# A change to a kernel

A Trainium2 kernel in Tile for eight cores. Each change is traced through the code before it is run; then its result is given, and at the end why.

## The inputs

From the reference program:

~~~python
D_MODEL = 1024
BATCH = 1
SEQ = 1024
DEPTH = 1
CTX_LEN = 256
GRID_W = 64
RG_WIDTH = D_MODEL
RG_HEADS = 8
RG_HEAD_DIM = RG_WIDTH // RG_HEADS
RG_C = 8.0
CONV_WIDTH = 4
CONV_PAD_LO = 1
S5_WIDTH = D_MODEL
S5_GROUP = 16
S5_GROUPS = S5_WIDTH // S5_GROUP
S5_STATE = 64
DT_MIN = 1e-3
DT_MAX = 1e-1
MIX_WIDTH = RG_WIDTH + S5_WIDTH
IN_WIDTH = 2 * RG_WIDTH + S5_WIDTH
D_FF = 4 * D_MODEL
N_MOD = 6
DEEPNORM_ALPHA = (2.0 * DEPTH) ** 0.25
DEEPNORM_BETA = (8.0 * DEPTH) ** -0.25
LN_EPS = 1e-5
kernel_name = 'hybrid_rglru_s5_deepnorm_prefix_dit'
~~~

The reference program's inputs, by name, type and shape, before any split over the cores:

~~~text
x: bfloat16 [1, 1024, 1024]
c: bfloat16 [1, 1024]
ctx: bfloat16 [1, 256, 1024]
c_ctx: bfloat16 [1024]
ada_w: bfloat16 [1, 1024, 6144]
ada_b: bfloat16 [1, 6144]
ln1_g: bfloat16 [1, 1024]
ln1_b: bfloat16 [1, 1024]
w_in: bfloat16 [1, 1024, 3072]
conv_w: bfloat16 [1, 4, 1024]
conv_b: bfloat16 [1, 1024]
rg_lambda: bfloat16 [1, 2, 1024]
rg_wa: bfloat16 [1, 2, 8, 128, 128]
rg_ba: bfloat16 [1, 2, 1024]
rg_wi: bfloat16 [1, 2, 8, 128, 128]
rg_bi: bfloat16 [1, 2, 1024]
s5_a_re: bfloat16 [1, 2, 64, 64]
s5_a_im: bfloat16 [1, 2, 64, 64]
s5_log_dt: bfloat16 [1, 2, 64]
s5_b_re: bfloat16 [1, 2, 64, 64, 16]
s5_b_im: bfloat16 [1, 2, 64, 64, 16]
s5_c_re: bfloat16 [1, 2, 64, 16, 64]
s5_c_im: bfloat16 [1, 2, 64, 16, 64]
s5_d: bfloat16 [1, 1024]
s5_glu_w: bfloat16 [1, 1024, 1024]
s5_glu_b: bfloat16 [1, 1024]
w_out: bfloat16 [1, 2048, 1024]
b_out: bfloat16 [1, 1024]
ln2_g: bfloat16 [1, 1024]
ln2_b: bfloat16 [1, 1024]
mlp_w1: bfloat16 [1, 1024, 4096]
mlp_b1: bfloat16 [1, 4096]
mlp_w2: bfloat16 [1, 4096, 1024]
mlp_b2: bfloat16 [1, 1024]
~~~

## The kernel

This version passes the check below. Parts that the changes do not touch are left out, as marked.

~~~python
import math
import numpy as np
import ml_dtypes
from concourse import mybir
import concourse.bass as bass
from concourse.libnrt import PhysicalAddress, logical_to_physical_core_id, get_dma_mask_from_physical
BF = mybir.dt.bfloat16
F32 = mybir.dt.float32
ACT = mybir.ActivationFunctionType
ALU = mybir.AluOpType
DEP = mybir.DependencyInfo(mybir.DependencyClass.Sync, mybir.DependencyReason.DATA)
ORD = mybir.DependencyInfo(mybir.DependencyClass.NoSync, mybir.DependencyReason.DATA)
G8 = [list(range(8))]
ALPHA = 2.0 ** 0.25
EPS = 1e-5
MAGIC = 1.5 * 2.0 ** 23
TWO_PI = 2.0 * math.pi
SIN_SCALE = TWO_PI * (1.0 - 3e-7)
CORES = ("core_a", "core_b", "hbm")
def input_shard_spec():
    s4 = (None, None, CORES, None)
    s5 = (None, None, CORES, None, None)
# ... lines 23 to 44 left out
class Peer:
    def __init__(self, src, dst):
        self.to = dict(pid=dst.pnc, routing_id=dst.rid, dma_engine_mask=get_dma_mask_from_physical(src.phys, dst.phys))
        self.inc = bin(self.to["dma_engine_mask"]).count("1")
def rank_pa(arm, rank):
    phys = logical_to_physical_core_id(arm.logical - arm.logical % 8 + rank, arm.node_id_4)
    return PhysicalAddress.from_phys(phys % 128, node_id=arm.node_id_4)
def constants():
    q = np.arange(8)
    expo = np.zeros((128, 33), np.float32)
    for par in range(2):
        expo[:64, par * 8:par * 8 + 8] = 15 - 2 * q - par
        expo[64:, par * 8:par * 8 + 8] = 2 * q + par
        expo[:64, 16 + par * 8:24 + par * 8] = 2 * q + 1 + par
        expo[64:, 16 + par * 8:24 + par * 8] = 16 - 2 * q - par
    cidx = np.broadcast_to(np.arange(80, dtype=np.float32), (128, 80))
    m16 = (np.arange(128)[:, None] % 16 == np.arange(16)[None, :]).astype(np.float32)
    return np.ascontiguousarray(np.concatenate([expo, cidx, m16], axis=1))
def kernel(tc, ins, outs):
    nc = tc.nc
    V, S, T, P, SP = nc.vector, nc.scalar, nc.tensor, nc.gpsimd, nc.sync
    pid = nc.partition_id()
    class Stream:
        def __init__(self, eng):
            self.eng, self.last, self.bb = eng, None, None
        def behind(self, ins):
            if self.last is not None and self.bb is nc.cur_bb:
                tc.add_manual_dep(ins, self.last.name, ORD, reason="order")
            self.last, self.bb = ins, nc.cur_bb
        def __getattr__(self, name):
            fn = getattr(self.eng, name)
            def call(*a, **k):
                r = fn(*a, **k)
                self.behind(r.ins)
                return r
            return call
    V, S, T, P, SP = (Stream(e) for e in (V, S, T, P, SP))
    def tt(out, a, b, op, eng=V):
        return eng.tensor_tensor(out, a, b, op)
    def ts(out, a, s1, op0, s2=None, op1=None, eng=V):
        if op1 is None:
            return eng.tensor_scalar(out, a, s1, None, op0)
        return eng.tensor_scalar(out, a, s1, s2, op0, op1)
    def after(later, earlier):
        tc.add_manual_dep(later.ins, earlier.ins.name, DEP, reason="pace")
        return later
    with tc.sbuf_pool(name="sb", bufs=1) as pool, tc.psum_pool(name="ps", bufs=8) as psp, \
            tc.tile_pool(name="dr", bufs=1, space=bass.MemoryType.DRAM) as dp:
        glu = pool.tile([128, 8, 1024], BF, name="glu")
        wo = pool.tile([128, 8, 1024], BF, name="wo")
        xtA = pool.tile([128, 8, 64], BF, name="xtA")
        xtB = pool.tile([128, 8, 64], BF, name="xtB")
        gT = pool.tile([128, 8, 128], BF, name="gT")
        rT = pool.tile([128, 8, 128], BF, name="rT")
        front = tc.sbuf_pool(name="front", bufs=1)
        fp = front.__enter__()
        def psum(shape, dt=F32):
            t = psp.tile(shape, dt, tag="ps", name="ps")
            return t
        def r8(ap):
            return ap.rearrange("(k p) -> k p", p=128)
        def ft(shape, name, dt=BF, tag=None):
            return fp.tile(shape, dt, name=name, tag=tag or name)
        vv = ft([128, 2, 8, 16, 16], "vv", tag="C")
# ... lines 109 to 112 left out
        xallC = ft([128, 8, 8, 32], "xallC")
        win = ft([128, 8, 3, 128], "win")
        winl = ft([128, 8, 3, 128], "winl")
        tmpa = ft([128, 8, 17, 16], "tmpa", tag="B")
        wkk = ft([128, 2, 8, 144], "wkk")
        xq = ft([128, 1024], "xq", tag="xq")
        cq = ft([32, 1024], "cq")
        m1a = ft([128, 8, 4], "m1a", F32)
        m2a = pool.tile([128, 8, 4], F32, name="m2a")
        c1cm = tc.collective(replica_groups=G8, shared_outs=[t[:] for t in (xallA, xallB, xallC, m1a, rT, gT, m2a)], sems=7)
        c1 = c1cm.__enter__()
        def send(slot, tile, out, in_, **how):
            inc = c1.remote_dma_broadcast_einops(out, in_, remote_sem=c1.sems[slot], **how)
            c1.wait_inc(c1.sems[slot], inc, acquire=[tile[:]])
            P.last, P.bb = c1.last_trigger.ins, nc.cur_bb
            return c1.last_trigger
        def gather(slot, tile, out, in_):
            return send(slot, tile, out, in_, repeat="R p f -> S p R f")
        ident = pool.tile([128, 128], BF, name="ident")
# ... lines 132 to 140 left out
        wg = ft([128, 4, 128], "wg")
        ada = ins["ada_w"][0].rearrange("(k p) c -> p k c", p=128)
        wv = ins["w_in"][0].rearrange("(k p) (s c) -> p k s c", p=128, s=3)
        SP.dma_start(out=xq[:], in_=ins["x"][0])
        SP.dma_start(out=prm[:, 1], in_=ins["s5_a_im"][0].rearrange("d g p -> g d p"))
        SP.dma_start(out=ldt[:], in_=ins["s5_log_dt"][0].rearrange("d g -> g d"))
        S.dma_start(out=ident[:], in_=nc.inline_tensor(np.eye(128, dtype=ml_dtypes.bfloat16), name="eye_tab")[:, :])
        S.dma_start(out=prm[:, 0], in_=ins["s5_a_re"][0].rearrange("d g p -> g d p"))
        S.dma_start(out=rowc[0:8, :], in_=r8(ins["c"][0]))
        S.dma_start(out=rowc[8:16, :], in_=r8(ins["c_ctx"]))
        P.dma_start(out=cq[:], in_=ins["ctx"][0])
        P.dma_start(out=rowa[:], in_=r8(ins["ada_b"][0]))
        P.dma_start(out=cst[:], in_=nc.inline_tensor(constants(), name="cst_tab")[:, :])
        SP.dma_start(out=ada1[:], in_=ada[:, :, bass.ds(pid * 256, 256)])
        SP.dma_start(out=win[:, :, 2, :], in_=wv[:, :, 2, bass.ds(pid * 128, 128)])
        P.dma_start(out=rows[5:7, :], in_=ins["rg_lambda"][0])
        P.dma_start(out=rows[7:9, :], in_=ins["rg_ba"][0])
        P.dma_start(out=rows[9:11, :], in_=ins["rg_bi"][0])
        P.dma_start(out=rows[0:4, :], in_=ins["conv_w"][0])
        bz = ft([128, 2, 1152], "bz")
        rgx = ft([128, 1286], "rgx")
        kt_ = ft([128, 2, 16, 16], "kt_")
        halfpi = ft([128, 1], "halfpi", F32)
        ones = pool.tile([128, 128], BF, name="ones")
        epst = pool.tile([128, 1], F32, name="epst")
        one1 = pool.tile([1, 128], BF, name="one1")
        zeros = pool.tile([128, 512], BF, name="zeros")
        V.memset(zeros[:], 0.0)
        V.memset(bz[:], 0.0)
        for z in (slice(0, 1), slice(257, 260), slice(1284, 1286)):
            V.memset(rgx[:, z], 0.0)
        V.memset(kt_[:, 0, 15], 0.0)
        V.memset(halfpi[:], math.pi / 2)
        V.memset(ones[:], 1.0 / 1024)
        V.memset(epst[:], EPS)
        V.memset(one1[:], 1.0)
        pxa = psum([128, 8, 128], BF)
        for k in range(8):
            T.transpose(pxa[:, k, :], xq[:, k * 128:(k + 1) * 128], ident[:])
        V.tensor_copy(xtA[:], pxa[:, :, 0:64])
        ptc = psum([128, 16], BF)
        T.transpose(ptc[:], rowc[:], ident[0:16, 0:16])
        vc = ft([128, 16], "vc", F32)
        tnc = ft([128, 16], "tnc", F32)
        S.activation(tnc[:], ptc[:], ACT.Tanh, scale=0.5)
        V.tensor_copy(vc[:], ptc[:])
        S.copy(xtB[:], pxa[:, :, 64:128])
        sil = pool.tile([128, 2, 8], BF, name="sil")
        V.scalar_tensor_tensor(sil[:].rearrange("p a b -> p (a b)"), tnc[:], 1.0, vc[:], ALU.add, ALU.mult)
# ... lines 190 to 199 left out
        for i, n in enumerate(("re", "im")):
            for d in range(2):
                after(SP.dma_start(out=bb[d * 64:(d + 1) * 64, i], in_=ins["s5_b_" + n][0, d].rearrange("g p h -> p g h")), m1_op)
        after(SP.dma_start(out=win[:, :, 0, :], in_=wv[:, :, 0, bass.ds(pid * 128, 128)]), m1_op)
        for i, n in enumerate(("re", "im")):
            after(SP.dma_start(out=cc[:, i], in_=ins["s5_c_" + n][0].rearrange("d g h p -> (g h) d p")), m1_op)
        P.dma_start(out=rows[4:5, :], in_=ins["conv_b"][:, :])
        P.dma_start(out=rows[11:12, :], in_=ins["s5_d"][:, :])
# ... lines 208 to 211 left out
        for k in range(8):
            T.transpose(pxc[:, k, :], cq[:, k * 128:(k + 1) * 128], ident[0:32, 0:32])
        pta = psum([128, 48], BF)
        T.transpose(pta[:], rowa[:], ident[0:48, 0:48])
# ... lines 216 to 225 left out
        ab = pool.tile([128, 48], F32, name="ab")
# ... lines 227 to 243 left out
        S.activation(xe[:], xe[:], ACT.Exp)
        S.activation(rho, X, ACT.Exp, scale=16.0)
        S.activation(th, X, ACT.Tanh, scale=0.5)
        sne = ft([128, 8, 33], "sne", F32)
        cse = ft([128, 8, 33], "cse", F32)
        S.activation(sne[:], fe[:], ACT.Sin, scale=SIN_SCALE)
        S.activation(fe[:], fe[:], ACT.Abs)
        S.activation(siny, f1, ACT.Sin, scale=SIN_SCALE)
        S.activation(cse[:], fe[:], ACT.Sin, scale=-SIN_SCALE, bias=halfpi[:])
        S.activation(sy, f1, ACT.Sin, scale=SIN_SCALE / 2)
        def warm_pe(n):
            p = psum([128, 512])
            for _ in range(n):
                T.matmul(p[:], ident[:], zeros[:], start=True, stop=True)
        warm_pe(9)
        m1f = ft([128, 2, 16], "m1f", F32)
        tt(m1f[:].rearrange("p b (r a) -> p r a b", a=2), m1a[:].rearrange("p r (a b) -> p r a b", a=2),
           ab[:, 0:16].rearrange("p (r a) -> p r a", a=2).unsqueeze(3).to_broadcast([128, 8, 2, 2]), ALU.add)
        sc1 = ft([128, 2, 8], "sc1", F32)
        ts(sc1[:], m1f[:, :, 8:16], 1.0, ALU.add)
        xtD = ft([128, 8, 32], "xtD")
        xtE = ft([128, 8, 32], "xtE", F32)
        tt(xtE[:], xtC[:], sc1[:, 1].unsqueeze(2).to_broadcast([128, 8, 32]), ALU.mult)
        shb = ft([128, 8], "shb")
        V.tensor_copy(shb[:], m1f[:, 0, 0:8])
        tt(xtD[:], xtE[:], m1f[:, 1, 0:8].unsqueeze(2).to_broadcast([128, 8, 32]), ALU.add)
        xc_sent = gather(3, xallC, xallC[:].rearrange("p r k t -> p r (k t)"), xtD[:].rearrange("p k t -> p (k t)"))
        for k in range(8):
            ts(winl[:, k, 2], win[:, k, 2], sc1[:, 0, k:k + 1], ALU.mult)
        pw = ft([128, 2, 8, 33], "pw")
        tt(pw[:, 1], xe[:], sne[:], ALU.mult)
        tt(pw[:, 0], xe[:], cse[:], ALU.mult)
        fr = ft([128, 8, 80], "fr", F32)
        nr = ft([128, 8, 80], "nr", F32)
        tt(fr[:], f16.unsqueeze(2).to_broadcast([128, 8, 80]), cidx.unsqueeze(1).to_broadcast([128, 8, 80]), ALU.mult, eng=P)
        ts(nr[:], fr[:], MAGIC, ALU.add, MAGIC, ALU.subtract, eng=P)
        tt(fr[:], fr[:], nr[:], ALU.subtract, eng=P)
        after(SP.dma_start(out=win[:, :, 1, :], in_=wv[:, :, 1, bass.ds(pid * 128, 128)]), xc_sent)
        for d in range(2):
            SP.dma_start(out=wg[:, d], in_=ins["rg_wa"][0, d, 0])
            SP.dma_start(out=wg[:, 2 + d], in_=ins["rg_wi"][0, d, 0])
        pace = []
        def load(out, in_):
            d = SP.dma_start(out=out, in_=in_)
            after(d, pace[-4] if len(pace) >= 4 else xc_sent)
            pace.append(d)
        ada2 = ft([128, 8, 512], "ada2", tag="ada")
        for k in range(0, 8, 2):
            load(ada2[:, k:k + 2], ada[:, k:k + 2, bass.ds(pid * 512 + 2048, 512)])
        rowsb = pool.tile([72, 128], BF, name="rowsb")
        for off, n, cnt in ((0, "s5_glu_b", 8), (8, "b_out", 8), (16, "ln1_g", 8), (24, "ln1_b", 8), (32, "mlp_b2", 8), (40, "mlp_b1", 16)):
            SP.dma_start(out=rowsb[off:off + cnt, :], in_=r8(ins[n][0]))
        gv = ins["s5_glu_w"][0].rearrange("(k p) c -> p k c", p=128)
        wov = ins["w_out"][0].rearrange("(k p) c -> p k c", p=128)
        def xrhs(k, h):
            return (xallA, xallB)[h][:, :, k, :]
        bias = ft([128, 3], "bias", F32)
        s5u = ft([128, 2, 8, 80], "s5u")
        pb2, pb0 = psum([128, 1]), psum([128, 1])
        pS = [psum([128, 8, 64]) for _ in range(2)]
        for k in range(8):
            T.matmul(pS[0][:], winl[:, k, 2, :], xrhs(k, 0), start=k == 0, stop=k == 7)
        for k in range(8):
            T.matmul(pb2[:], win[:, k, 2, :], shb[:, k:k + 1], start=k == 0, stop=k == 7)
        for k in range(8):
            T.matmul(pS[1][:], winl[:, k, 2, :], xrhs(k, 1), start=k == 0, stop=k == 7)
        pcc = psum([128, 2, 128], BF)
        for i in range(2):
            T.transpose(pcc[:, i, :], cc[:, i].rearrange("q d p -> q (d p)"), ident[:])
        ptr_ = psum([128, 12], BF)
        T.transpose(ptr_[:], rows[:], ident[0:12, 0:12])
        S.copy(pxv[:, 0], pw[:, 0, :, 0:16].unsqueeze(3).to_broadcast([128, 8, 16, 16]))
        S.copy(pxv[:, 1], pw[:, 1, :, 0:16].unsqueeze(3).to_broadcast([128, 8, 16, 16]))
        px = ft([128, 2, 8, 17, 16], "px")
        for i in range(2):
            P.tensor_copy(px[:, i], pw[:, i, :, 16:33].unsqueeze(3).to_broadcast([128, 8, 17, 16]))
        tt(den, are, are, ALU.mult)
        tt(u0, aim, aim, ALU.mult)
# ... lines 322 to 348 left out
        tt(bbar[:, 1], btmp[:, 2], btmp[:, 3], ALU.add)
        V.tensor_copy(bias[:, 2:3], pb2[:])
        for k in range(8):
            ts(winl[:, k, 0], win[:, k, 0], sc1[:, 0, k:k + 1], ALU.mult)
        for k in range(8):
            T.matmul(pb0[:], win[:, k, 0, :], shb[:, k:k + 1], start=k == 0, stop=k == 7)
        pR = [psum([128, 8, 64]) for _ in range(2)]
        for h in range(2):
            for k in range(8):
                T.matmul(pR[h][:], winl[:, k, 0, :], xrhs(k, h), start=k == 0, stop=k == 7)
        pSc = psum([128, 256])
        for k in range(8):
            T.matmul(pSc[:], win[:, k, 2, :], xallC[:, :, k, :], start=k == 0, stop=k == 7)
        pRc = psum([128, 256])
        for k in range(8):
            T.matmul(pRc[:], win[:, k, 0, :], xallC[:, :, k, :], start=k == 0, stop=k == 7)
        ts(s5u[:, 1, :, 16:80], pS[1][:], bias[:, 2:3], ALU.add)
        vec = pool.tile([128, 12], F32, name="vec")
        V.tensor_copy(vec[:], ptr_[:])
        V.tensor_copy(bias[:, 0:1], pb0[:])
        def col(i):
            return vec[:, i:i + 1]
        half = ft([128, 5], "half", F32)
        ts(half[:, 0:1], col(4), 0.5, ALU.mult)
        ts(half[:, 1:5], vec[:, 7:11], 0.5, ALU.mult)
        dcw = ft([128, 4, 128], "dcw")
        for k in range(4):
            ts(dcw[:, k], ident[:], col(k), ALU.mult, 0.5, ALU.mult, eng=P)
        S.activation(s5u[:, 0, :, 16:80], pS[0][:], ACT.Identity, bias=bias[:, 2:3])
        ct = ft([128, 3, 8, 16], "ct")
        S.copy(ct[:, 0].rearrange("p g h -> p (g h)"), pcc[:, 0])
        S.activation(ct[:, 1].rearrange("p g h -> p (g h)"), pcc[:, 1], ACT.Copy, scale=-1.0)
        S.activation(ct[:, 2].rearrange("p g h -> p (g h)"), pcc[:, 0], ACT.Copy, scale=-1.0)
        rots = ft([128, 8, 80], "rots")
        rotc = ft([128, 8, 80], "rotc")
        S.activation(rots[:], fr[:], ACT.Sin, scale=SIN_SCALE)
        S.activation(fr[:], fr[:], ACT.Abs)
        S.activation(rotc[:], fr[:], ACT.Sin, scale=-SIN_SCALE, bias=halfpi[:])
        rgo = rgx[:, 260:1284].rearrange("p (r h w) -> p h r w", h=2, w=64)
        S.activation(rgo[:, 0], pR[0][:], ACT.Identity, bias=bias[:, 0:1])
        lamn = ft([128, 2], "lamn", F32)
        S.activation(lamn[:], vec[:, 5:7], ACT.Softplus, scale=-1.0)
        gdum = ft([128, 1], "gdum", F32)
        S.activation(gdum[:], lamn[:, 0:1], ACT.Gelu_apprx_tanh)
        S.copy(s5u[:, :, :, 0:16], pSc[:].rearrange("p (c q k) -> p k q c", k=2, q=8))
        S.copy(rgx[:, 1:257], pRc[:])
        vt = tmpa[:, :, 0:16]
        def bj(i):
            return bbar[:, i].unsqueeze(2).to_broadcast([128, 8, 16, 16])
        pj = [pxv[:, i] for i in range(2)]
        tt(vv[:, 0], pj[0], bj(0), ALU.mult)
        tt(vt, pj[1], bj(1), ALU.mult)
        tt(vv[:, 0], vv[:, 0], vt, ALU.subtract)
        tt(vv[:, 1], pj[0], bj(1), ALU.mult)
        ts(rgo[:, 1], pR[1][:], bias[:, 0:1], ALU.add)
        s2 = ft([128, 2], "s2", F32)
        k4 = ft([128, 2], "k4", F32)
        ts(s2[:], lamn[:], -4.0, ALU.mult)
        ts(k4[:], lamn[:], 2.0, ALU.mult)
        wy = ft([128, 2, 8, 17, 16], "wy")
        tmpc = ft([128, 8, 17, 16], "tmpc")
        def cj(i):
            return ct[:, i].unsqueeze(2).to_broadcast([128, 8, 17, 16])
        tt(wy[:, 1], pw[:, 0, :, 16:33].unsqueeze(3).to_broadcast([128, 8, 17, 16]), cj(1), ALU.mult, eng=P)
        tt(tmpc[:], pw[:, 1, :, 16:33].unsqueeze(3).to_broadcast([128, 8, 17, 16]), cj(2), ALU.mult, eng=P)
        tt(wy[:, 1], wy[:, 1], tmpc[:], ALU.add, eng=P)
        u5 = ft([128, 2, 8, 96], "u5")
        scu = dp.tile([2, 8, 16, 8, 80], BF, name="scu")
        SP.dma_start(out=scu[:].rearrange("k g h q c -> (g h) k (q c)"), in_=s5u[:].rearrange("p k q c -> p k (q c)"))
        for q in range(8):
            SP.dma_start(out=u5[q * 16:(q + 1) * 16, :, :, 0:80].rearrange("p k g c -> p (k g) c"),
                         in_=scu[:, :, :, q, :].rearrange("k g h c -> h (k g) c"))
        for k in range(8):
            load(glu[:, k], gv[:, k])
        for k in range(4):
            load(wo[:, k], wov[:, 8 + k])
        for k in range(8):
            ts(winl[:, k, 1], win[:, k, 1], sc1[:, 0, k:k + 1], ALU.mult)
        tt(wy[:, 0], px[:, 0], cj(0), ALU.mult)
        xc = ft([128, 1280], "xc", tag="cq")
        chunks = [(0, 256, 0), (256, 512, 259), (768, 512, 771)]
        for ci, (o, n, b0) in enumerate(chunks):
            p = psum([128, 512])
            for k in range(4):
                T.matmul(p[:, 0:n], dcw[:, k], rgx[:, b0 + k:b0 + k + n], start=k == 0, stop=k == 3)
            if ci == 1:
                ts(xc[:, o:o + n], p[:, 0:n], half[:, 0:1], ALU.add)
            else:
                S.activation(xc[:, o:o + n], p[:, 0:n], ACT.Identity, bias=half[:, 0:1])
        tt(vt, pj[1], bj(0), ALU.mult)
        tt(vv[:, 1], vv[:, 1], vt, ALU.add)
        tr = ft([128, 2, 1280], "tr")
        ti = ft([128, 2, 1280], "ti")
        def gate(w, dst, d):
            for (o, n, b0) in chunks:
                p = psum([128, 512])
                T.matmul(p[:, 0:n], wg[:, w + d], xc[:, o:o + n], start=True, stop=True)
                S.activation(dst[:, d, o:o + n], p[:, 0:n], ACT.Tanh, bias=half[:, 1 + w + d:2 + w + d])
        ws = ft([128, 2, 2, 8, 128], "ws", tag="W")
        def wst(i, kt):
            pw_ = psum([128, 8, 128], BF)
            for g in range(8):
                T.transpose(pw_[:, g, :], vv[:, i, g, kt * 8:kt * 8 + 8, :].rearrange("p e h -> p (e h)"), ident[:])
            (S.copy if i * kt else V.tensor_copy)(ws[:, i, kt], pw_[:])
        gate(0, tr, 0)
        gate(0, tr, 1)
        for i in range(2):
            for kt in range(2):
                wst(i, kt)
        pm = psum([128, 4])
        for i in range(4):
            for k in range(8):
                T.matmul(pm[:, i:i + 1], ada2[:, k, i * 128:(i + 1) * 128], sil[:, 0, k:k + 1], start=k == 0, stop=k == 7)
        m2 = pool.tile([128, 4], F32, name="m2")
        ts(m2[:], pm[:], 0.5, ALU.mult)
        gather(6, m2a, m2a[:], m2[:])
        gate(2, ti, 0)
        gate(2, ti, 1)
        tmpb = ft([128, 8, 17, 16], "tmpb", tag="B")
        tt(tmpb[:], px[:, 1], cj(1), ALU.mult)
        tt(wy[:, 0], wy[:, 0], tmpb[:], ALU.add)
        P.tensor_copy(u5[:, :, :, 80:96], u5[:, :, :, 0:16])
        P.tensor_copy(bz[:].rearrange("p i (g x) -> p i g x", x=144)[:, :, :, 0:16], bbar[:])
        rhoa = ft([128, 8, 80], "rhoa", F32)
        P.tensor_copy(rhoa[:], rho.unsqueeze(2).to_broadcast([128, 8, 80]))
        P.memset(rhoa[:, :, 0:1], 0.0)
        ptb = psum([128, 56], BF)
        T.transpose(ptb[:], rowsb[0:56, :], ident[0:56, 0:56])
        vecb = pool.tile([128, 56], F32, name="vecb")
        sb = ft([128, 2, 8, 80], "sb_", tag="sb")
        for gq in range(2):
            for i in range(2):
                p = psum([128, 4, 80])
                for gi in range(4):
                    g = gq * 4 + gi
                    for kt in range(2):
                        T.matmul(p[0:64, gi], ws[:, i, kt, g, 0:64], u5[:, kt, g, 0:80], start=kt == 0, stop=kt == 1)
                    for kt in range(2):
                        T.matmul(p[64:128, gi], ws[:, i, kt, g, 64:128], u5[:, kt, g, 95:15:-1], start=kt == 0, stop=kt == 1)
                (V.tensor_copy if i else S.copy)(sb[:, i, gq * 4:gq * 4 + 4], p[:])
        a_ = ft([128, 2, 1280], "a_", F32, tag="W")
        uu = ft([128, 2, 1280], "uu", tag="px")
        S.copy(vecb[:], ptb[:])
        glub, bout, l1g, l1b, mb2, mb1 = (vecb[:, a:b] for a, b in ((0, 8), (8, 16), (16, 24), (24, 32), (32, 40), (40, 56)))
        md = pool.tile([128, 32], F32, name="md")
        tt(md[:], m2a[:].rearrange("p r f -> p (r f)"), ab[:, 16:48], ALU.add, eng=P)
        g1, sh2, sc2, g2 = md[:, 0:8], md[:, 8:16], md[:, 16:24], md[:, 24:32]
        gb, g1h, glubh, gu, bu, gb2, ga2 = (pool.tile([128, 8], F32, name=n) for n in ("gb", "g1h", "glubh", "gu", "bu", "gb2", "ga2"))
        tt(gb[:], g1, bout, ALU.mult, eng=P)
        ts(g1h[:], g1, 0.5, ALU.mult, eng=P)
        ts(glubh[:], glub, 0.5, ALU.mult, eng=P)
        ts(gu[:], sc2, 1.0, ALU.add, eng=P)
        tt(bu[:], gu[:], l1b, ALU.mult, eng=P)
# ... lines 502 to 507 left out
        for d in range(1):
            S.activation(uu[:, d], tr[:, d], ACT.Tanh, scale=k4[:, d:d + 1], bias=k4[:, d:d + 1])
        for d in range(1, 2):
            S.activation(uu[:, d], tr[:, d], ACT.Tanh, scale=k4[:, d:d + 1], bias=k4[:, d:d + 1])
        pk = [psum([128, 17, 16]) for _ in range(2)]
        for g in range(8):
            for i in range(2):
                for d in range(2):
                    ps_ = slice(d * 64, d * 64 + 64)
                    T.matmul(pk[d][:], bz[ps_, i, g * 128:(g + 1) * 128], wy[ps_, i, g], start=g == 0 and i == 0, stop=g == 7 and i == 1)
        gin = ft([128, 2, 8, 80], "gin", tag="gin")
        gt = ft([128, 2, 8, 80], "gt", tag="gt")
# ... lines 520 to 528 left out
        base = pool.tile([128, 8, 128], BF, name="base")
# ... lines 530 to 532 left out
        kmid = ft([128, 16], "kmid", F32)
        S.copy(kt_[:, 0, 0:7], pk[1][:, 1:8])
        S.copy(kt_[:, 0, 8:15], pk[0][:, 8:15])
        V.tensor_copy(kt_[:, 1, 0:8], pk[1][:, 8:16])
        V.tensor_copy(kt_[:, 1, 8:16], pk[0][:, 0:8])
        V.scalar_tensor_tensor(kmid[:], m16, col(11), pk[0][:, 16], ALU.mult, ALU.add)
        tt(kt_[:, 0, 7], kmid[:], pk[1][:, 16], ALU.add)
        scr = dp.tile([2, 128, 256], BF, name="scr")
        SP.dma_start(out=scr[:].rearrange("u p x -> p u x"), in_=kt_[:].rearrange("p u l h -> p u (l h)"))
        for j in range(8):
            o = (7 - j) * 16
            SP.dma_start(out=wkk[j * 16:(j + 1) * 16].rearrange("p u g x -> p (u g) x"), in_=scr[:, :, o:o + 144].rearrange("u (g c) x -> c (u g) x", c=16))
        for k in range(4, 8):
            load(wo[:, k], wov[:, 8 + k])
        for d in range(1):
            S.activation(a_[:, d], tr[:, d], ACT.Exp, scale=s2[:, d:d + 1], bias=s2[:, d:d + 1])
        for d in range(1, 2):
            S.activation(a_[:, d], tr[:, d], ACT.Exp, scale=s2[:, d:d + 1], bias=s2[:, d:d + 1])
        gst = ft([128, 2, 8, 80], "gst")
        for i in range(2):
            V.tensor_tensor_scan(gst[:, i].rearrange("p g c -> p (g c)"), rhoa[:].rearrange("p g c -> p (g c)"),
                                 gin[:, i].rearrange("p g c -> p (g c)"), 0.0, ALU.mult, ALU.add)
        hh5 = ft([128, 2, 8, 64], "hh5", tag="sb")
# ... lines 556 to 564 left out
        for k in range(8):
            T.matmul(pb1[:], win[:, k, 1, :], shb[:, k:k + 1], start=k == 0, stop=k == 7)
        V.tensor_copy(bias[:, 1:2], pb1[:])
        gg = ft([128, 1024], "gg", tag="fr")
        pg = []
        for h in range(2):
            p = psum([128, 8, 64])
            pg.append(p)
            for k in range(8):
                T.matmul(p[:], winl[:, k, 1, :], xrhs(k, h), start=k == 0, stop=k == 7)
        for d in range(2):
            S.activation(uu[:, d], uu[:, d], ACT.Sqrt)
            b = ti[:, d]
            V.scalar_tensor_tensor(b, a_[:, d], 1.0, b, ALU.add, ALU.mult)
            tt(b, uu[:, d], b, ALU.mult)
            if d == 0:
                V.tensor_tensor_scan(b, a_[:, 0], b, 0.0, ALU.mult, ALU.add)
            else:
                V.tensor_tensor_scan(ti[:, 1, 255::-1], a_[:, 1, 255::-1], ti[:, 1, 255::-1], 0.0, ALU.mult, ALU.add)
                V.tensor_tensor_scan(ti[:, 1, 1279:255:-1], a_[:, 1, 1279:255:-1], ti[:, 1, 1279:255:-1], ti[:, 1, 0:1], ALU.mult, ALU.add)
        warm_pe(5)
        gs = ft([128, 8, 2, 64], "gs", tag="gst")
        for mt in range(2):
            p = psum([128, 8, 64])
            for g in range(8):
                o = p[:, g]
                for i in range(2):
                    e0 = 8 * mt
                    T.matmul(o, wy[:, i, g, e0:e0 + 8, :].rearrange("p l h -> p (l h)"), hh5[:, i, g, :], start=i == 0, stop=False)
                for kt in range(2):
                    wk = wkk[:, 0, g, 0:128] if mt == kt else wkk[:, 1, g, 0:128] if mt < kt else wkk[:, 1, g, 16:144]
                    T.matmul(o, wk, u5[:, kt, g, 16:80], start=False, stop=kt == 1)
            S.activation(gs[:, :, mt, :], p[:], ACT.Gelu_apprx_tanh)
        g_sent = send(5, gT, gT[:], gs[:].rearrange("p g h w -> p g (h w)"), rearrange="R (S h) g c -> S (g h) R c", sizes={"h": 16})
        warm_pe(8)
        for h in range(2):
            S.activation(gg[:].rearrange("p (r h w) -> p h r w", h=2, w=64)[:, h], pg[h][:], ACT.Gelu_apprx_tanh, bias=bias[:, 1:2])
        rgs = ft([128, 1024], "rgs", tag="gin")
        hs = ft([128, 1024], "hs", tag="xq")
        tt(hs[:], ti[:, 0, 256:], ti[:, 1, 256:], ALU.add)
        tt(rgs[:], hs[:], gg[:], ALU.mult)
        send(4, rT, rT[:], rgs[:].rearrange("p (s c) -> p s c", s=8), rearrange="R P S F -> S P R F")
        c1cm.__exit__(None, None, None)
        front.__exit__(None, None, None)
        tailp = tc.sbuf_pool(name="tail", bufs=1, reuse_waits="tile")
        tp = tailp.__enter__()
        wo2 = tp.tile([128, 8, 1024], BF, name="wo2")
        for k in range(8):
            load(wo2[:, k], wov[:, k])
            if k < 4:
                after(pace[-1], g_sent)
        w1 = [tp.tile([128, 8, 512], BF, name=f"w1_{i}") for i in range(4)]
        w2 = [tp.tile([128, 4, 1024], BF, name=f"w2_{i}") for i in range(4)]
        w1v = ins["mlp_w1"][0].rearrange("(k p) c -> p k c", p=128)
        w2v = ins["mlp_w2"][0].rearrange("(k p) c -> p k c", p=128)
        for i in range(4):
            for k in range(0, 8, 2):
                load(w1[i][:, k:k + 2], w1v[:, k:k + 2, i * 512:(i + 1) * 512])
        for i in range(4):
            for f in range(4):
                load(w2[i][:, f], w2v[:, i * 4 + f])
        lrow = tp.tile([1, 2, 1024], BF, name="lrow")
        for i, n in enumerate(("ln2_g", "ln2_b")):
            P.dma_start(out=lrow[:, i], in_=ins[n][:, :])
        oa = tp.tile([128, 8, 1024], BF, name="oa")
        P.memset(oa[:], 0.0)
        s5T = tp.tile([128, 8, 128], BF, name="s5T")
        sg = tp.tile([128, 8, 128], BF, name="sg")
        for mo in range(8):
                p = psum([128, 128])
                for k in range(8):
                    T.matmul(p[:], glu[:, k, mo * 128:(mo + 1) * 128], gT[:, k, :], start=k == 0, stop=k == 7)
                S.activation(sg[:, mo], p[:], ACT.Tanh, scale=0.5, bias=glubh[:, mo:mo + 1])
                V.scalar_tensor_tensor(s5T[:, mo], sg[:, mo], 1.0, gT[:, mo], ALU.add, ALU.mult)
        grow = tp.tile([128, 2, 1024], BF, name="grow")
        warm = tp.tile([128, 1], F32, name="warm")
        S.activation(warm[:], sg[:, 7, 0:1], ACT.Abs_reciprocal_sqrt, bias=epst[:])
        base1 = tp.tile([128, 8, 128], F32, name="base1")
        for mo in range(8):
            o = psum([128, 128])[:]
            for k in range(8):
                T.matmul(o, wo[:, k, mo * 128:(mo + 1) * 128], s5T[:, k, :], start=k == 0, stop=k == 7)
            V.scalar_tensor_tensor(base1[:, mo], o, g1h[:, mo:mo + 1], base[:, mo], ALU.mult, ALU.add)
        vb1 = tp.tile([128, 8, 128], BF, name="vb1")
        sq = tp.tile([128, 8, 128], BF, name="sq")
        pmean = psum([128, 128])
        pvar = psum([128, 128])
        for mo in range(8):
# ... lines 653 to 657 left out
            if mo in (2, 3, 4, 5):
                i = mo - 2
                pg = psum([128, 512])
                T.matmul(pg[:], one1[:], lrow[:, i // 2, i % 2 * 512:i % 2 * 512 + 512], start=True, stop=True)
                S.copy(grow[:, i // 2, i % 2 * 512:i % 2 * 512 + 512], pg[:])
            for m in ([mo - 2] if mo > 1 else []) + ([6, 7] if mo == 7 else []):
                T.matmul(pmean[:], ones[:], vb1[:, m], start=m == 0, stop=m == 7)
                T.matmul(pvar[:], ones[:], sq[:, m], start=m == 0, stop=m == 7)
        warm_pe(6)
        msq = tp.tile([128, 128], F32, name="msq")
        mean = tp.tile([128, 128], BF, name="mean")
        var = tp.tile([128, 128], F32, name="var")
        rs = tp.tile([128, 128], BF, name="rs")
        S.activation(msq[:], pmean[:], ACT.Square)
        V.tensor_copy(mean[:], pmean[:])
        tt(var[:], pvar[:], msq[:], ALU.subtract)
        S.activation(rs[:], var[:], ACT.Abs_reciprocal_sqrt, bias=epst[:])
        n1 = tp.tile([128, 8, 128], BF, name="n1")
        u2 = tp.tile([128, 8, 128], BF, name="u2")
        u2p = tp.tile([128, 8, 128], BF, name="u2p")
        sendp = tp.tile([128, 8, 128], F32, name="sendp")
        recvp = tp.tile([128, 8, 128], F32, name="recvp")
        for q in range(2):
            sl = slice(q * 4, q * 4 + 4)
            tt(n1[:, sl], vb1[:, sl], mean[:].unsqueeze(1).to_broadcast([128, 4, 128]), ALU.subtract)
            tt(n1[:, sl], n1[:, sl], rs[:].unsqueeze(1).to_broadcast([128, 4, 128]), ALU.mult)
            for k in range(q * 4, q * 4 + 4):
                if k % 2 == 0:
# ... lines 686 to 688 left out
        with tc.collective(replica_groups=G8, shared_outs=[u2p[:], recvp[:], oa[:]], sems=5) as cl:
# ... lines 690 to 693 left out
            base2 = tp.tile([128, 8, 128], F32, name="base2")
            for k in range(8):
                ts(base2[:, k], n1[:, k], ga2[:, k:k + 1], ALU.mult, gb2[:, k:k + 1], ALU.add, eng=P)
            hm = tp.tile([128, 16, 2, 128], BF, name="hm")
# ... lines 698 to 722 left out
            v2 = tp.tile([128, 8, 128], BF, name="v2")
            sq2 = tp.tile([128, 8, 128], BF, name="sq2")
            ot = tp.tile([128, 1024], BF, name="ot")
            st = tp.tile([128, 4], F32, name="st")
            tg = tp.tile([128, 512], BF, name="tg")
            def mm(tok, mos, p):
                for i, mo in enumerate(mos):
                    for f in range(16):
                        T.matmul(p[:, i], w2[f // 4][:, f % 4, mo * 128:(mo + 1) * 128], hm[:, f, 0, tok], start=f == 0, stop=f == 15)
            def sums(h):
                tok = slice(h * 64, h * 64 + 64)
                return [psum([128, 1])[tok] for _ in range(2)], psum([128, 8, 128], BF)[tok]
            def stats(h, pst, ptv, mos):
                tok = slice(h * 64, h * 64 + 64)
                for mo in mos:
                    T.matmul(pst[0], v2[:, mo, tok], ones[:, 0:1], start=mo == 0, stop=mo == 7)
                for mo in mos:
                    T.transpose(ptv[:, mo], v2[:, mo, tok], ident[:])
                for mo in mos:
                    T.matmul(pst[1], sq2[:, mo, tok], ones[:, 0:1], start=mo == 0, stop=mo == 7)
            def norm(h, pst, ptv):
                tok = slice(h * 64, h * 64 + 64)
                mu, nb, rs2, nm = (st[tok, i:i + 1] for i in range(4))
# ... lines 746 to 801 left out
~~~

## The check

Each version is built for the chip and then run in the instruction-level simulator with its race detector on. The run must end, and the outputs must be finite and agree with the reference within bounds. A version can fail by a data race, a semaphore race, a deadlock, NaN or inf, wrong values, a read of memory that it has not written, or a refusal by the build. The simulator fills memory that was never written with NaN and refuses most reads of bytes that still belong to an earlier tile. Tile gives a tile its slot at its first write; tiles of one tag take their slots in the order in which the code first writes them, while other ready work may be reordered; a deadlock over slots is found when the kernel is built.

## Change 1, to the kernel above

~~~diff
--- before.py
+++ after.py
@@ -160,6 +160,7 @@
         bz = ft([128, 2, 1152], "bz")
         rgx = ft([128, 1286], "rgx")
         kt_ = ft([128, 2, 16, 16], "kt_")
+        onef = ft([128, 1], "onef", F32)
         halfpi = ft([128, 1], "halfpi", F32)
         ones = pool.tile([128, 128], BF, name="ones")
         epst = pool.tile([128, 1], F32, name="epst")
@@ -171,6 +172,7 @@
             V.memset(rgx[:, z], 0.0)
         V.memset(kt_[:, 0, 15], 0.0)
         V.memset(halfpi[:], math.pi / 2)
+        V.memset(onef[:], 1.0)
         V.memset(ones[:], 1.0 / 1024)
         V.memset(epst[:], EPS)
         V.memset(one1[:], 1.0)
@@ -288,11 +290,7 @@
             after(d, pace[-4] if len(pace) >= 4 else xc_sent)
             pace.append(d)
         ada2 = ft([128, 8, 512], "ada2", tag="ada")
-        for k in range(0, 8, 2):
-            load(ada2[:, k:k + 2], ada[:, k:k + 2, bass.ds(pid * 512 + 2048, 512)])
         rowsb = pool.tile([72, 128], BF, name="rowsb")
-        for off, n, cnt in ((0, "s5_glu_b", 8), (8, "b_out", 8), (16, "ln1_g", 8), (24, "ln1_b", 8), (32, "mlp_b2", 8), (40, "mlp_b1", 16)):
-            SP.dma_start(out=rowsb[off:off + cnt, :], in_=r8(ins[n][0]))
         gv = ins["s5_glu_w"][0].rearrange("(k p) c -> p k c", p=128)
         wov = ins["w_out"][0].rearrange("(k p) c -> p k c", p=128)
         def xrhs(k, h):
@@ -307,6 +305,9 @@
             T.matmul(pb2[:], win[:, k, 2, :], shb[:, k:k + 1], start=k == 0, stop=k == 7)
         for k in range(8):
             T.matmul(pS[1][:], winl[:, k, 2, :], xrhs(k, 1), start=k == 0, stop=k == 7)
+        pSc = psum([128, 256])
+        for k in range(8):
+            T.matmul(pSc[:], win[:, k, 2, :], xallC[:, :, k, :], start=k == 0, stop=k == 7)
         pcc = psum([128, 2, 128], BF)
         for i in range(2):
             T.transpose(pcc[:, i, :], cc[:, i].rearrange("q d p -> q (d p)"), ident[:])
@@ -356,9 +357,6 @@
         for h in range(2):
             for k in range(8):
                 T.matmul(pR[h][:], winl[:, k, 0, :], xrhs(k, h), start=k == 0, stop=k == 7)
-        pSc = psum([128, 256])
-        for k in range(8):
-            T.matmul(pSc[:], win[:, k, 2, :], xallC[:, :, k, :], start=k == 0, stop=k == 7)
         pRc = psum([128, 256])
         for k in range(8):
             T.matmul(pRc[:], win[:, k, 0, :], xallC[:, :, k, :], start=k == 0, stop=k == 7)
@@ -375,10 +373,25 @@
         for k in range(4):
             ts(dcw[:, k], ident[:], col(k), ALU.mult, 0.5, ALU.mult, eng=P)
         S.activation(s5u[:, 0, :, 16:80], pS[0][:], ACT.Identity, bias=bias[:, 2:3])
+        S.copy(s5u[:, :, :, 0:16], pSc[:].rearrange("p (c q k) -> p k q c", k=2, q=8))
         ct = ft([128, 3, 8, 16], "ct")
         S.copy(ct[:, 0].rearrange("p g h -> p (g h)"), pcc[:, 0])
         S.activation(ct[:, 1].rearrange("p g h -> p (g h)"), pcc[:, 1], ACT.Copy, scale=-1.0)
         S.activation(ct[:, 2].rearrange("p g h -> p (g h)"), pcc[:, 0], ACT.Copy, scale=-1.0)
+        u5 = ft([128, 2, 8, 96], "u5")
+        scu = dp.tile([2, 8, 16, 8, 80], BF, name="scu")
+        SP.dma_start(out=scu[:].rearrange("k g h q c -> (g h) k (q c)"), in_=s5u[:].rearrange("p k q c -> p k (q c)"))
+        for k in range(0, 8, 2):
+            load(ada2[:, k:k + 2], ada[:, k:k + 2, bass.ds(pid * 512 + 2048, 512)])
+        for q in range(8):
+            SP.dma_start(out=u5[q * 16:(q + 1) * 16, :, :, 0:80].rearrange("p k g c -> p (k g) c"),
+                         in_=scu[:, :, :, q, :].rearrange("k g h c -> h (k g) c"))
+        for off, n, cnt in ((0, "s5_glu_b", 8), (8, "b_out", 8), (16, "ln1_g", 8), (24, "ln1_b", 8), (32, "mlp_b2", 8), (40, "mlp_b1", 16)):
+            SP.dma_start(out=rowsb[off:off + cnt, :], in_=r8(ins[n][0]))
+        for k in range(8):
+            load(glu[:, k], gv[:, k])
+        for k in range(4):
+            load(wo[:, k], wov[:, 8 + k])
         rots = ft([128, 8, 80], "rots")
         rotc = ft([128, 8, 80], "rotc")
         S.activation(rots[:], fr[:], ACT.Sin, scale=SIN_SCALE)
@@ -389,9 +402,13 @@
         lamn = ft([128, 2], "lamn", F32)
         S.activation(lamn[:], vec[:, 5:7], ACT.Softplus, scale=-1.0)
         gdum = ft([128, 1], "gdum", F32)
-        S.activation(gdum[:], lamn[:, 0:1], ACT.Gelu_apprx_tanh)
-        S.copy(s5u[:, :, :, 0:16], pSc[:].rearrange("p (c q k) -> p k q c", k=2, q=8))
+        S.activation(gdum[:], lamn[:, 0:1], ACT.Exp, scale=-1.0)
+        def scale_gate(ks):
+            for k in ks:
+                S.activation(winl[:, k, 1], win[:, k, 1], ACT.Identity, scale=sc1[:, 0, k:k + 1])
+        scale_gate(range(4))
         S.copy(rgx[:, 1:257], pRc[:])
+        scale_gate(range(4, 8))
         vt = tmpa[:, :, 0:16]
         def bj(i):
             return bbar[:, i].unsqueeze(2).to_broadcast([128, 8, 16, 16])
@@ -405,6 +422,8 @@
         k4 = ft([128, 2], "k4", F32)
         ts(s2[:], lamn[:], -4.0, ALU.mult)
         ts(k4[:], lamn[:], 2.0, ALU.mult)
+        tt(vt, pj[1], bj(0), ALU.mult)
+        tt(vv[:, 1], vv[:, 1], vt, ALU.add)
         wy = ft([128, 2, 8, 17, 16], "wy")
         tmpc = ft([128, 8, 17, 16], "tmpc")
         def cj(i):
@@ -412,19 +431,6 @@
         tt(wy[:, 1], pw[:, 0, :, 16:33].unsqueeze(3).to_broadcast([128, 8, 17, 16]), cj(1), ALU.mult, eng=P)
         tt(tmpc[:], pw[:, 1, :, 16:33].unsqueeze(3).to_broadcast([128, 8, 17, 16]), cj(2), ALU.mult, eng=P)
         tt(wy[:, 1], wy[:, 1], tmpc[:], ALU.add, eng=P)
-        u5 = ft([128, 2, 8, 96], "u5")
-        scu = dp.tile([2, 8, 16, 8, 80], BF, name="scu")
-        SP.dma_start(out=scu[:].rearrange("k g h q c -> (g h) k (q c)"), in_=s5u[:].rearrange("p k q c -> p k (q c)"))
-        for q in range(8):
-            SP.dma_start(out=u5[q * 16:(q + 1) * 16, :, :, 0:80].rearrange("p k g c -> p (k g) c"),
-                         in_=scu[:, :, :, q, :].rearrange("k g h c -> h (k g) c"))
-        for k in range(8):
-            load(glu[:, k], gv[:, k])
-        for k in range(4):
-            load(wo[:, k], wov[:, 8 + k])
-        for k in range(8):
-            ts(winl[:, k, 1], win[:, k, 1], sc1[:, 0, k:k + 1], ALU.mult)
-        tt(wy[:, 0], px[:, 0], cj(0), ALU.mult)
         xc = ft([128, 1280], "xc", tag="cq")
         chunks = [(0, 256, 0), (256, 512, 259), (768, 512, 771)]
         for ci, (o, n, b0) in enumerate(chunks):
@@ -435,8 +441,7 @@
                 ts(xc[:, o:o + n], p[:, 0:n], half[:, 0:1], ALU.add)
             else:
                 S.activation(xc[:, o:o + n], p[:, 0:n], ACT.Identity, bias=half[:, 0:1])
-        tt(vt, pj[1], bj(0), ALU.mult)
-        tt(vv[:, 1], vv[:, 1], vt, ALU.add)
+        tt(wy[:, 0], px[:, 0], cj(0), ALU.mult)
         tr = ft([128, 2, 1280], "tr")
         ti = ft([128, 2, 1280], "ti")
         def gate(w, dst, d):
@@ -469,7 +474,7 @@
         tt(wy[:, 0], wy[:, 0], tmpb[:], ALU.add)
         P.tensor_copy(u5[:, :, :, 80:96], u5[:, :, :, 0:16])
         P.tensor_copy(bz[:].rearrange("p i (g x) -> p i g x", x=144)[:, :, :, 0:16], bbar[:])
-        rhoa = ft([128, 8, 80], "rhoa", F32)
+        rhoa = ft([128, 8, 80], "rhoa", F32, tag="nr")
         P.tensor_copy(rhoa[:], rho.unsqueeze(2).to_broadcast([128, 8, 80]))
         P.memset(rhoa[:, :, 0:1], 0.0)
         ptb = psum([128, 56], BF)
@@ -574,14 +579,15 @@
                 T.matmul(p[:], winl[:, k, 1, :], xrhs(k, h), start=k == 0, stop=k == 7)
         for d in range(2):
             S.activation(uu[:, d], uu[:, d], ACT.Sqrt)
-            b = ti[:, d]
-            V.scalar_tensor_tensor(b, a_[:, d], 1.0, b, ALU.add, ALU.mult)
-            tt(b, uu[:, d], b, ALU.mult)
-            if d == 0:
-                V.tensor_tensor_scan(b, a_[:, 0], b, 0.0, ALU.mult, ALU.add)
-            else:
-                V.tensor_tensor_scan(ti[:, 1, 255::-1], a_[:, 1, 255::-1], ti[:, 1, 255::-1], 0.0, ALU.mult, ALU.add)
-                V.tensor_tensor_scan(ti[:, 1, 1279:255:-1], a_[:, 1, 1279:255:-1], ti[:, 1, 1279:255:-1], ti[:, 1, 0:1], ALU.mult, ALU.add)
+        S.activation(tr[:, 1], a_[:, 1], ACT.Identity, bias=onef[:])
+        V.scalar_tensor_tensor(ti[:, 0], a_[:, 0], 1.0, ti[:, 0], ALU.add, ALU.mult)
+        tt(ti[:, 0], uu[:, 0], ti[:, 0], ALU.mult)
+        V.tensor_tensor_scan(ti[:, 0], a_[:, 0], ti[:, 0], 0.0, ALU.mult, ALU.add)
+        tt(ti[:, 1], tr[:, 1], ti[:, 1], ALU.mult)
+        tt(ti[:, 1], uu[:, 1], ti[:, 1], ALU.mult)
+        for hi, lo, init in ((256, 0, None), (1280, 896, 0), (896, 256, 896)):
+            sl = slice(hi - 1, lo - 1 if lo else None, -1)
+            V.tensor_tensor_scan(ti[:, 1, sl], a_[:, 1, sl], ti[:, 1, sl], 0.0 if init is None else ti[:, 1, init:init + 1], ALU.mult, ALU.add)
         warm_pe(5)
         gs = ft([128, 8, 2, 64], "gs", tag="gst")
         for mt in range(2):
@@ -601,8 +607,20 @@
             S.activation(gg[:].rearrange("p (r h w) -> p h r w", h=2, w=64)[:, h], pg[h][:], ACT.Gelu_apprx_tanh, bias=bias[:, 1:2])
         rgs = ft([128, 1024], "rgs", tag="gin")
         hs = ft([128, 1024], "hs", tag="xq")
-        tt(hs[:], ti[:, 0, 256:], ti[:, 1, 256:], ALU.add)
-        tt(rgs[:], hs[:], gg[:], ALU.mult)
+        s5T = pool.tile([128, 8, 128], BF, name="s5T")
+        sg = ft([128, 8, 128], "sg", tag="cq")
+        def rg_end(eng, lo, hi):
+            tt(hs[:, lo:hi], ti[:, 0, 256 + lo:256 + hi], ti[:, 1, 256 + lo:256 + hi], ALU.add, eng=eng)
+            tt(rgs[:, lo:hi], hs[:, lo:hi], gg[:, lo:hi], ALU.mult, eng=eng)
+        rg_end(P, 640, 1024)
+        for mo in range(8):
+            p = psum([128, 128])
+            for k in range(8):
+                T.matmul(p[:], glu[:, k, mo * 128:(mo + 1) * 128], gT[:, k, :], start=k == 0, stop=k == 7)
+            S.activation(sg[:, mo], p[:], ACT.Tanh, scale=0.5, bias=glubh[:, mo:mo + 1])
+            if mo == 4:
+                rg_end(V, 0, 640)
+            V.scalar_tensor_tensor(s5T[:, mo], sg[:, mo], 1.0, gT[:, mo], ALU.add, ALU.mult)
         send(4, rT, rT[:], rgs[:].rearrange("p (s c) -> p s c", s=8), rearrange="R P S F -> S P R F")
         c1cm.__exit__(None, None, None)
         front.__exit__(None, None, None)
@@ -628,17 +646,9 @@
             P.dma_start(out=lrow[:, i], in_=ins[n][:, :])
         oa = tp.tile([128, 8, 1024], BF, name="oa")
         P.memset(oa[:], 0.0)
-        s5T = tp.tile([128, 8, 128], BF, name="s5T")
-        sg = tp.tile([128, 8, 128], BF, name="sg")
-        for mo in range(8):
-                p = psum([128, 128])
-                for k in range(8):
-                    T.matmul(p[:], glu[:, k, mo * 128:(mo + 1) * 128], gT[:, k, :], start=k == 0, stop=k == 7)
-                S.activation(sg[:, mo], p[:], ACT.Tanh, scale=0.5, bias=glubh[:, mo:mo + 1])
-                V.scalar_tensor_tensor(s5T[:, mo], sg[:, mo], 1.0, gT[:, mo], ALU.add, ALU.mult)
         grow = tp.tile([128, 2, 1024], BF, name="grow")
         warm = tp.tile([128, 1], F32, name="warm")
-        S.activation(warm[:], sg[:, 7, 0:1], ACT.Abs_reciprocal_sqrt, bias=epst[:])
+        S.activation(warm[:], epst[:], ACT.Abs_reciprocal_sqrt, bias=epst[:])
         base1 = tp.tile([128, 8, 128], F32, name="base1")
         for mo in range(8):
             o = psum([128, 128])[:]
~~~

### Trace

1. Hunks in order.
 - H1, H2: new `onef` [128,1] F32 in `front`, memset to 1.0 on V.
 - H3, H7: the `ada2` and `rowsb` DMAs move down behind the `scu` DMA; `u5`, `scu` and the `glu`/`wo` loads move up.
 - H4, H5: the `pSc` matmuls move before `pcc`, so the order of first writes under tag "ps" changes.
 - H6: `pSc` is evacuated earlier on S.
 - H8: `gdum` uses Exp; `winl[:, k, 1]` is scaled on S instead of V.
 - H9 to H12: the second half of `vv[:, 1]` moves up; `wy[:, 0]` moves after the convolution.
 - H13: `rhoa` takes tag "nr".
 - H14: `tr[:, 1]` is reused for a+1; the reversed scan is split in three.
 - H15, H16: `s5T` goes to `pool`, `sg` to tag "cq"; the GLU loop runs before `send(4, ...)`; `rg_end` is split over P and V; `warm` reads `epst`.

2. `onef`: `V.memset(onef[:], 1.0)` stands in the prologue, and the only reader is `S.activation(tr[:, 1], a_[:, 1], ACT.Identity, bias=onef[:])`. It is a [128,1] SBUF pointer operand in F32, the same form as `halfpi`. The bytes are written under that name before the read.

3. PSUM slots, eight under "ps". The new order of first writes is pS0, pb2, pS1, pSc, pcc, ptr_, pb0, pR0, pR1, pRc. Can the ninth and tenth tiles get slots?
 - pR1 needs one release. `V.tensor_copy(bias[:, 2:3], pb2[:])` precedes the `winl[:, k, 0]` scaling on V and needs nothing from pR1. If the slot must instead be that of pS0, its reader is the S activation into `s5u[:, 0, :, 16:80]`, with the `pxv` copies before it on S.
 - pRc needs a second release: pb2, or pS1 through `ts(s5u[:, 1, :, 16:80], pS[1][:], ...)`. That line is written after pRc but runs on V with no operand from T's later work.
 - Neither chain returns to pR1 or pRc. `S.copy(rgx[:, 1:257], pRc[:])` follows on S only after those releases. Lines 322 to 348 are left out and are not guessed at.

4. `pSc` reads `xallC` earlier. T now waits there for the gather in slot 3. Could a core's arrival depend on T work behind that wait? The gather's input is `xtD`, made on V from `xtC`, `sc1` and `m1f`, all fed before this point. The send and its `c1.wait_inc(..., acquire=[tile[:]])` precede the matmuls in the text. Every peer sends without needing its own pSc, so no cycle across cores forms.

5. `s5u` into `scu`. Three writers cover it: V for [1, 16:80], S for [0, 16:80], and S for [:, 0:16] from pSc. All three now precede the DMA in the text. The rearrangement gives [128,2,8,16], matching the destination. `u5` columns 0:80 come back through `scu`, a tracked DRAM tile, and 80:96 are still copied later by P.

6. The SP queue. Does the `scu` DMA, waiting for S, block a load that S, V or T needs first? `win[:, :, 2]`, `win[:, :, 0]`, `cc`, `win[:, :, 1]` and `wg` are all issued earlier on SP. Behind it are `ada2` (read by `pm`), `rowsb` (read by `ptb`), `glu` and `wo`, all read later in the text. For `load`, `pace` is still empty at the first `ada2` piece: trips one to four depend on `xc_sent`, and the first `glu` piece depends on `pace[-4]`, the first `ada2` piece. That is the same chain as before. The `rowsb` offsets cover rows 0 to 55, exactly what `rowsb[0:56, :]` transposes.

7. `scale_gate`. `range(4)` and `range(4, 8)` cover all eight k. The scale is the [128,1] F32 column `sc1[:, 0, k:k + 1]`, legal as a per-partition pointer in ACTIVATE, which computes func(scale * in + bias) by the Trainium skill, "ScalarE: Activation LUTs". The readers are the `pg` matmuls much later. `win[:, :, 1]` waits only for `xc_sent`, so S is not stuck. `gdum` has no printed reader, and Exp with `scale=-1.0` of `lamn`, a Softplus output, is finite.

8. `vv` and `wy`. The sequence for `vv[:, 1]` stays product, `vt`, sum. `vt` is overwritten only after the subtract into `vv[:, 0]`, on the same engine and tracked. `tmpb`, next in tag "B", comes later still. `wy[:, 0]` is formed before `tmpb` is added, and `px` is still held, since `uu` (tag "px") is first written after `px[:, 1]` is read.

9. `rhoa` in tag "nr". Both tiles are [128,8,80] F32. The last printed reader of `nr` is the P subtract into `fr`; `rhoa` is first written on P far later. The slot changes hands after that release.

10. The recurrence. Is `tr[:, 1]` still needed? Its printed readers, Tanh into `uu` and Exp into `a_`, stand earlier on S. The new value a+1 is rounded to bf16 before multiplying, one extra rounding of a number between 1 and 2.
 The slices are:
 - (256, 0, None) gives `slice(255, None, -1)`, initial value 0.0.
 - (1280, 896, 0) gives 1279 down to 896. Since `init` is 0 and not None, it starts from `ti[:, 1, 0:1]`.
 - (896, 256, 896) gives 895 down to 256, starting from `ti[:, 1, 896:897]`, the last element just produced.
 All 1280 positions are covered once. The carry at 896 gains a bf16 rounding, small for these bounds. The carry is a read of fresh V output, and the Trainium skill, "VectorE: DVE Perf Modes", warns that DRAIN does not make this safe; Tile tracks the overlap in `ti` and emits the semaphore.

11. `rg_end`. P takes 640 to 1024 and V 0 to 640: disjoint and complete. Operands `ti`, `gg`, `hs` and `rgs` are all SBUF, so P can access them. P reads `ti` from 896 up, after the scans that wrote it. `hs` (tag "xq") and `rgs` (tag "gin") follow tiles last read earlier. `gg` is complete on S before the loop.

12. The GLU loop before the send. `gT` is now read inside the collective; is arrival covered? `send(5, ...)` issues the trigger and then a `wait_inc` that acquires `gT`, the pattern under which `xallA` and `m2a` are already read inside. A peer's `gT` send depends on no `rT`. At mo 0 to 3, V waits on `sg`, S on T, T on `gT`. At mo 4, V's `rg_end` needs only `gg` and the scans. `send(4, ...)` then waits for both parts of `rgs`. No cycle appears.

13. Lifetimes and space. `sg` (2048 bytes) fits tag "cq", already 2560 bytes for `xc`; the last printed readers of `xc` are the gate matmuls. `sg` has no printed reader after `front` closes, because `warm` now uses `epst`: 1/sqrt(2e-5), finite. `s5T` outlives `front` because it is in `pool`. The front phase gains 2048 plus a small pad and loses 2560; the tail gains 2048 and loses 4096. Space shrinks in both.

14. Weighing: no fault follows from the printed lines. The riskiest new access is T reading `gT` before the collective closes, closed by `c1.wait_inc(c1.sems[slot], inc, acquire=[tile[:]])`. Next is the slot order around pRc, closed by the pb2 copy and the pS1 evacuation. The forecast is a pass, with leftover doubt on unseen lines.

Verdict before the run: it passes the check (chance of passing: 86 in 100).

### Result

The version passed the check.

## Why change 1 passed

A near version deadlocked:

~~~text
concourse.bass_interp.DeadlockException: Deadlock detected!
Core 0, ins I-1102, BassTilePoolBoundary (release boundary of pool front) from kernel.py::626 deadlocked waiting for instruction I-1162, InstActivation from kernel.py::77 to complete in instruction I-1102
Core 0, ins I-1102, BassTilePoolBoundary (release boundary of pool front) from kernel.py::626 deadlocked waiting for instruction I-3441, BassTileRelease from test.py::544 to start in instruction I-1102
[cut]
~~~

From that version to this one:

~~~diff
--- before.py
+++ after.py
@@ -475,5 +475,5 @@
         P.tensor_copy(u5[:, :, :, 80:96], u5[:, :, :, 0:16])
         P.tensor_copy(bz[:].rearrange("p i (g x) -> p i g x", x=144)[:, :, :, 0:16], bbar[:])
-        rhoa = ft([128, 8, 80], "rhoa", F32)
+        rhoa = ft([128, 8, 80], "rhoa", F32, tag="nr")
         P.tensor_copy(rhoa[:], rho.unsqueeze(2).to_broadcast([128, 8, 80]))
         P.memset(rhoa[:, :, 0:1], 0.0)
@@ -608,6 +608,6 @@
         rgs = ft([128, 1024], "rgs", tag="gin")
         hs = ft([128, 1024], "hs", tag="xq")
-        s5T = ft([128, 8, 128], "s5T", tag="nr")
-        sg = ft([128, 8, 128], "sg", tag="rhoa")
+        s5T = pool.tile([128, 8, 128], BF, name="s5T")
+        sg = ft([128, 8, 128], "sg", tag="cq")
         def rg_end(eng, lo, hi):
             tt(hs[:, lo:hi], ti[:, 0, 256 + lo:256 + hi], ti[:, 1, 256 + lo:256 + hi], ALU.add, eng=eng)
@@ -649,5 +649,5 @@
         grow = tp.tile([128, 2, 1024], BF, name="grow")
         warm = tp.tile([128, 1], F32, name="warm")
-        S.activation(warm[:], sg[:, 7, 0:1], ACT.Abs_reciprocal_sqrt, bias=epst[:])
+        S.activation(warm[:], epst[:], ACT.Abs_reciprocal_sqrt, bias=epst[:])
         base1 = tp.tile([128, 8, 128], F32, name="base1")
         for mo in range(8):
~~~

The easiest place to break is the lifetime of the two tiles pulled ahead of `front.__exit__(None, None, None)`. After that exit the `base1` matmuls still read `s5T`. What keeps this right is `s5T = pool.tile([128, 8, 128], BF, name="s5T")`, since `pool` stays open, together with `S.activation(warm[:], epst[:], ...)`, which leaves `sg` no printed reader after the close. So `sg` may live in `front` under tag "cq".

The near version held both tiles in `front` and read both after the exit. Its message has I-1102, the "release boundary of pool front", waiting for InstActivation I-1162 and BassTileRelease I-3441. I-1162 is likely the `warm` activation reading `sg[:, 7, 0:1]`, and I-3441 likely a release of `sg` or `s5T`; the message names neither tile. That activation writes `warm`, a tail tile, which likely needs the space the boundary frees: a cycle.

The deciding rule is that a pool's closing boundary waits for its tiles' releases, and a release waits for every reader. The first half is in the message; which tiles are read late is in the code. In the kernel before the change, `tp.tile` held both, opened after the exit. The near version's deadlock gives no program, so nothing reaches a chip. The passing version on a chip: not run.

The trace in hindsight. The forecast was right. Step 13 decided it: `s5T` "outlives `front` because it is in `pool`", and `sg` "has no printed reader after `front` closes".

Step 1 is false in its hunk numbers: "H13: `rhoa` takes tag "nr"" and "H15, H16". The diff has 14 hunks, and its numbers are wrong from H7 on: the `ada2` and `scu` moves are in the 3rd, 6th and 9th, `gdum` and `scale_gate` are the 7th, the `vv` and `wy` moves are the 8th to the 10th, `rhoa` is the 11th, the scan the 12th, the GLU move the 13th and the tail the 14th.

Step 14 ranks the early `gT` read as the riskiest access, whereas the near version broke on pool lifetime.

Step 3 rests partly on left-out lines 322 to 348; the pass settles that the PSUM slot order builds, and that the bf16 carry of step 10 stays within bounds.

To carry over. When work is moved ahead of a pool's close, list every later reader of each tile it writes: a reader past the close that itself writes a tile in the space the close frees can form a cycle, and keeping the tile it reads in a pool that stays open, or giving the reader another operand, avoids it.
